# A change to a kernel

A Trainium2 kernel in raw Bass. Each change is traced through the code before it is run; then its result is given, and at the end why.

## The inputs

From the reference program:

~~~python
D_MODEL = 1024
BATCH = 1
SEQ = 512
DEPTH = 2
N_META = 16
D_MIX = D_MODEL
LRU_WIDTH = D_MIX // 2
LRU_HEADS = 8
LRU_HEAD_DIM = LRU_WIDTH // LRU_HEADS
CONV_WIDTH = 4
LRU_C = 8.0
MLA_HEADS = 8
QK_NOPE = 64
QK_ROPE = 32
V_DIM = (D_MIX - LRU_WIDTH) // MLA_HEADS
Q_LORA = 3 * D_MODEL // 8
KV_LORA = D_MODEL // 4
IN_COLS = 2 * LRU_WIDTH + Q_LORA + KV_LORA + QK_ROPE
D_FF = 11 * D_MODEL // 4
ROPE_THETA = 10000.0
Q_BLOCK = 128
EPS = 1e-6
kernel_name = 'hymba_rglru_mla_macaron_sandwich'
~~~

The reference program's inputs, by name, type and shape:

~~~text
x: float32 [1, 512, 1024]
meta_tokens: float32 [16, 1024]
ffn1_pre_g: float32 [2, 1024]
ffn1_w_gate: float32 [2, 1024, 2816]
ffn1_w_up: float32 [2, 1024, 2816]
ffn1_w_down: float32 [2, 2816, 1024]
ffn1_post_g: float32 [2, 1024]
mix_pre_g: float32 [2, 1024]
w_in: float32 [2, 1024, 1696]
lru_conv_w: float32 [2, 4, 512]
lru_conv_b: float32 [2, 512]
lru_w_a: float32 [2, 8, 64, 64]
lru_b_a: float32 [2, 512]
lru_w_x: float32 [2, 8, 64, 64]
lru_b_x: float32 [2, 512]
lru_lambda: float32 [2, 512]
mla_q_norm_g: float32 [2, 384]
mla_w_uq: float32 [2, 384, 768]
mla_kv_norm_g: float32 [2, 256]
mla_w_ukv: float32 [2, 256, 1024]
lru_out_g: float32 [2, 512]
mla_out_g: float32 [2, 512]
w_out: float32 [2, 1024, 1024]
mix_post_g: float32 [2, 1024]
ffn2_pre_g: float32 [2, 1024]
ffn2_w_gate: float32 [2, 1024, 2816]
ffn2_w_up: float32 [2, 1024, 2816]
ffn2_w_down: float32 [2, 2816, 1024]
ffn2_post_g: float32 [2, 1024]
~~~

## The kernel

This version passes the check below. Parts that the changes do not touch are left out, as marked.

~~~python
from contextlib import ExitStack
import numpy as np
import concourse.bass as bass
from concourse import mybir
F32 = mybir.dt.float32
F32R = mybir.dt.float32r
BF16 = mybir.dt.bfloat16
ALU = mybir.AluOpType
ACT = mybir.ActivationFunctionType
AX = mybir.AxisListType
P = 128
EPS = 1e-6
LRU_C = 8.0
N_META = 16
SEQ = 512
T = N_META + SEQ
# ... lines 17 to 20 left out
W = 512
WC = W // P
HEADS = 8
NOPE = 64
ROPE = 32
VD = 64
QL = 384
QC = QL // P
KVL = 256
KVC = KVL // P
ROPE_THETA = 10000.0
RING = 4
MASKED = -1e30
PARAMS = [
    ("ffn1_pre_g", DC), ("ffn1_post_g", DC), ("mix_pre_g", DC), ("mix_post_g", DC),
    ("ffn2_pre_g", DC), ("ffn2_post_g", DC), ("lru_conv_w", CONV * WC), ("lru_conv_b", WC),
    ("lru_b_a", WC), ("lru_b_x", WC), ("lru_lambda", WC), ("mla_q_norm_g", QC),
    ("mla_kv_norm_g", KVC), ("lru_out_g", WC), ("mla_out_g", WC),
]
PCOL = {}
NPAR = 0
# ... lines 42 to 51 stand in the diff
STAT_AFTER = {2: 2, 3: 7}
ACT_ORDER = {
    0: {(0, 0): [("hi", 0)], (0, 3): [("hi", 1)], (0, 8): [("hi", 2)], (1, 1): [("hi", 3)],
        (1, 4): [("pre", 0)]},
    2: {(0, 3): [("out", 6), ("hi", 0)], (0, 6): [("hi", 1)], (0, 8): [("out", 7), ("hi", 2)],
        (1, 2): [("hi", 3)], (1, 4): [("pre", 0)]},
    3: {(-1, 6): [("hi", 0)], (0, 0): [("out", 5)], (0, 3): [("out", 6)], (0, 4): [("hi", 1)],
        (0, 7): [("out", 7)], (0, 8): [("hi", 2)], (1, 1): [("hi", 3)], (1, 3): [("pre", 0)]},
# ... lines 60 to 63 left out
def build_program(nc, a, out, depth, d_ff):
    FC = d_ff // P
    FH = FC // 2
    MAXT = max(FH, DC)
# ... lines 68 to 70 left out
    slot0 = []
# ... lines 72 to 77 left out
    U = {}
# ... lines 79 to 102 left out
    def trimmed(b):
        return b >= NB - 2
    def unit_q(b, hd):
        return U[b, "q"] + hd
    def pair_of(u):
        return PAIR_OF[u]
    def free_for(u):
        return NTH[u] + 1
# ... lines 111 to 116 stand in the diff
        last = DC - 1 - lead
        per = [last + 1 - lead + (k - lead) for k in split]
        first = DC - split[b]
        if m < first:
# ... lines 121 to 126 left out
    def out_slot(b, m):
        return slot0[b] + (S_OUT + m if b % 3 == 1 else 2 * FC + 2 * m + 1)
# ... lines 129 to 134 left out
    with ExitStack() as ctx:
        def sem(name):
            return ctx.enter_context(nc.semaphore(name))
# ... lines 138 to 147 left out
        CH = T * 4
# ... lines 149 to 155 left out
        whi = sb("whi", [P, RING, MAXT * P], F32R)
        wlo = sb("wlo", [P, RING, MAXT * P], F32R)
# ... lines 158 to 161 left out
        consts = sb("consts", [P, NCONST], F32)
# ... lines 163 to 182 left out
        ylh = over("ylh", [P, WC, T], F32R, xr_at)
        gr_at = off[0]
        gr = over("gr", [P, WC, T], F32)
        xc = over("xc", [P, WC, T], F32)
# ... lines 187 to 189 left out
        vt = over("vt", [P, 5, HEADS * VD], F32, xch_at)
# ... lines 191 to 203 left out
        ckvh = over("ckvh", [P, KVC, T], F32R)
        ckvl = over("ckvl", [P, KVC, T], F32R)
        assert 4 * HEADS * VD * 4 + HEADS * VD * 4 <= 2 * QC * CH
        prob = [over(f"prob{i}", [P, T], F32, z_at + c * CH) for i, c in enumerate((0, 1, 3))]
        probT = [over(f"probT{i}", [P, 5 * P], F32, z_at + 4 * CH + i * 5 * P * 4) for i in range(3)]
        prob.append(over("prob3", [P, T], F32, z_at + 4 * CH + 3 * 5 * P * 4))
        assert 5 * CH + 3 * 5 * P * 4 <= (QC + 3 * KVC) * CH
        ropet = [over("ropet0", [P, T], F32, z_at + 2 * CH), over("ropet1", [P, T], F32)]
        kt_of = [sb_at(f"kt{i}", at, [P, 4, T], F32) for i, at in enumerate((xh_at, xl_at))]
        qt_of = [sb_at(f"qt{i}", at + 4 * CH, [P, 4, T], F32) for i, at in enumerate((xh_at, xl_at))]
        f_mix = [sb_at(f"f_mix{i}", at, [P, WC, T], F32) for i, at in enumerate((gr_at, ig_at))]
# ... lines 215 to 223 left out
        def pair(i):
            return ps[:, i * 1024:(i + 1) * 1024]
        ident = consts[:, C_ID:C_ID + P]
        ones = consts[:, C_ONE:C_ONE + P]
# ... lines 228 to 233 stand in the diff
        def toks(t2, trim):
            return t2[:, N_META:T] if trim else t2[:, 0:T]
        def span(trim, s):
            return (N_META + s * (SEQ // 2), SEQ // 2) if trim else (s * HALF, HALF)
        def half(t2, trim, s):
            t0, nt = span(trim, s)
            return t2[:, t0:t0 + nt]
# ... lines 241 to 248 left out
        def bank(u, trim, s):
            c0 = pair_of(u) * 1024 + s * 512
            return ps[:, c0:c0 + span(trim, s)[1]]
# ... lines 252 to 264 left out
        raw_full = [sem(f"raw_full{i}") for i in range(RING)]
        hi_ready = sem("hi_ready")
        lo_ready = sem("lo_ready")
        slots_used = sem("slots_used")
        psum_free = [sem(f"psum_free{i}") for i in range(4)]
# ... lines 270 to 308 left out
        gelu_ready = sem("gelu_ready")
# ... lines 310 to 312 left out
        rs_lru = sem("rs_lru")
        yn_ready = sem("yn_ready")
        ylh_ready = sem("ylh_ready")
# ... lines 316 to 318 left out
        v_mm = sem("v_mm")
# ... lines 320 to 322 left out
        s0_max = sem("s0_max")
# ... lines 324 to 350 left out
        NQ = 4
# ... lines 352 to 361 left out
        def before(e):
            hd, i = e // NQ, e % NQ
            if i == NQ - 1:
                return e - NQ if hd else None
            n = 3 * hd + i - 4
            return n // 3 * NQ + n % 3 if n >= 0 else None
        def score_cols(e):
            c0, nk = place(e), keys_of(e % NQ + 1)
            if e % NQ < NQ - 1:
                return ps[:, c0:c0 + nk]
            return ps[:, c0:c0 + 1024].rearrange("p (a b) -> p a b", a=2)[:, :, 0:HALF]
        def turned_cols(e):
            return ps[:, place(e):place(e) + (e % NQ + 2) * P]
        def meta_turned(c, n):
            return ps[0:N_META, 3 * 512 + c:3 * 512 + c + n]
        def block_of(j):
            return (0, N_META) if j == 0 else (N_META + (j - 1) * P, P)
        def n_meta_layers(l):
            return l
        block = ctx.enter_context(nc.Block())
# ... lines 382 to 388 stand in the diff
                l, s0 = b // 3, slot0[b]
                if b % 3 == 1:
                    for n in range(S_OUT):
                        if n < S_GATE:
                            src = a["w_in"][l, n]
                        elif n == S_GATE:
                            src = a["w_gates"][l]
                        elif n < S_K:
                            src = a["w_in"][l, n - 1]
                        elif n == S_K:
                            src = a["w_k"][l]
                        elif n < S_V:
                            src = a["w_q"][l, n - S_Q]
                        else:
# ... lines 403 to 408 stand in the diff
                            sp.dma_start(ropet[0][:, :], a["rope"][0]).then_inc(rope0_in, 16)
                    with sp.Fori(0, DC // 4) as j:
                        for m in range(4):
                            load(s0 + S_OUT + m, a["w_out"][l, j * 4 + m], j * 4)
                else:
                    name = "ffn1" if b % 3 == 0 else "ffn2"
                    with sp.Fori(0, FC // 2) as j:
# ... lines 416 to 418 left out
                    with sp.Fori(0, DC // 2) as j:
# ... lines 420 to 422 left out
            for s in range(2):
                for k in range(DC):
                    sp.wait_ge(h_ready, seam_n(NB - 1, s, k))
                    sp.dma_start(out[k][:, s * (SEQ // 2):(s + 1) * (SEQ // 2)], half(h[:, k, :], True, s))\
                        .then_inc(out_done, 16)
            sp.wait_ge(out_done, 16 * 2 * DC)
        @block.gpsimd
        def _(pool):
            def lo(n, adv=0):
                pool.wait_ge(hi_ready, n + 1 + adv)
# ... lines 433 to 437 left out
                ins.then_inc(lo_ready, 1)
# ... lines 439 to 466 left out
            for b in range(NB):
                seam(b)
                lo_run(slot0[b] + RING, slot0[b + 1] if b + 1 < NB else NSLOT)
        @block.scalar
        def _(act):
            chain = Chain(act, act_chain)
            act.dma_start(par[:, :, :], a["params"]).then_inc(par_in, 16)
            for i, (s, k0, nk) in enumerate(H_PARTS):
# ... lines 475 to 477 left out
                if i == 0:
                    act.dma_start(consts[:, :], a["consts"]).then_inc(consts_in, 16)
            def tables(i):
                act.add_instruction(mybir.InstLoadActFuncSet(name=nc.get_next_instruction_name(),
                                                             act_func_set_id=i, ins=[], outs=[]))
# ... lines 483 to 488 stand in the diff
                nc.scalar.activation(halves(dst, trim), unit(u, trim), ACT.Ln, scale=1.0 / n,
                                     bias=eps).then_inc(psum_free[pair_of(u)], 1)
                act.wait_ge(psum_free[pair_of(u)], read_out(u))
                return nc.scalar.activation(toks(dst, trim), toks(dst, trim), ACT.Exp, scale=-0.5, bias=bias)
            def rms_ln_half(dst, u, n, trim, s):
                return nc.scalar.activation(half(dst, trim, s), bank(u, trim, s), ACT.Ln, scale=1.0 / n,
                                            bias=eps)
            def operand_half(b, k, s):
                l, trim = b // 3, b > 0 and trimmed(b - 1)
                g = ("ffn1_pre_g", "mix_pre_g", "ffn2_pre_g")[b % 3]
                if b == 0:
                    for i, (hs, k0, _) in enumerate(H_PARTS):
# ... lines 501 to 504 left out
                nc.scalar.activation(half(xh[:, k, :], trim, s), half(h[:, k, :], trim, s), ACT.Copy,
                                     scale=col(g, l, k)).then_inc(xh_ready, 1)
# ... lines 507 to 511 left out
            def rs_pre_half(b, s):
# ... lines 513 to 517 left out
                else:
                    ln.then_inc(psum_free[pair_of(u)], 1)
                    act.wait_ge(psum_free[pair_of(u)], read_out(u))
# ... lines 521 to 524 left out
            def output_chunk(b, m):
                trim, u = trimmed(b), U[b, "out"] + m
                act.wait_ge(slots_used, slot_used(out_slot(b, m)))
# ... lines 528 to 531 left out
                nc.scalar.activation(halves(f(b, m), trim), unit(u, trim), ACT.Copy,
                                     scale=post_gain(b, m)).then_inc(psum_free[pair_of(u)], 1)
            def output_half(b, m, s):
# ... lines 535 to 537 left out
                else:
                    act.wait_ge(slots_used, slot_used(out_slot(b, m)))
# ... lines 540 to 542 left out
                ins = nc.scalar.activation(half(f(b, m), trim, s), bank(u, trim, s), ACT.Copy,
                                           scale=post_gain(b, m))
                if s == 1:
                    ins.then_inc(psum_free[pair_of(u)], 1)
# ... lines 547 to 579 left out
            nc.scalar.activation(small[:, 0:depth * WC], small[:, 0:depth * WC], ACT.Exp,
                                 scale=-1.0).then_inc(setup_exp, 1)
            def ffn(b):
                s0, f0 = slot0[b], (b // 3 * 2 + b % 3 // 2) * FC
                u0, trim = U[b, "gu"], b > 0 and trimmed(b - 1)
                def hidden(m, it=0):
                    adv = it * RING
                    ug = u0 + 2 * m
                    mm = m + 2 * it
                    act.wait_ge(psum_free[pair_of(ug)], read_out(ug) + it)
                    nc.scalar.activation(toks(tmp[2], trim), toks(tmp[0], trim), ACT.Silu).then_inc(silu_ready, 1)
                    hi(s0 + 2 * m + RING, adv)
                    act.wait_ge(hid_ready, f0 + mm + 1)
                    nc.scalar.activation(toks(hidh[:, mm, :], trim), toks(tmp[3], trim),
                                         ACT.Copy).then_inc(hidh_ready, 1)
# ... lines 595 to 607 left out
            def mixer(b):
# ... lines 609 to 611 left out
                for c in range(WC):
                    act.wait_ge(xc_ready, WC * l + c + 1)
                    nc.scalar.activation(xch[:, c, :], xc[:, c, :], ACT.Copy).then_inc(xch_ready, 1)
# ... lines 615 to 617 left out
                for g, dst in enumerate((rg, ig)):
                    for c in range(WC):
# ... lines 620 to 622 left out
                        else:
                            act.wait_ge(slots_used, slot_used(s0 + S_GATE))
                        nc.scalar.activation(halves(dst[:, c, :], False), unit(u, False), ACT.Tanh,
                                             scale=0.5, bias=half_b[:, l, g, c:c + 1])\
                            .then_inc(psum_free[pair_of(u)], 1)
                    hi(s0 + 10 + g)
                for c in range(QC):
                    u = U[b, "cq"] + c
                    act.wait_ge(psum_free[pair_of(u)], read_out(u))
                    nc.scalar.activation(cqh[:, c, :], cq[:, c, :], ACT.Copy,
                                         scale=col("mla_q_norm_g", l, c)).then_inc(cqh_ready, 1)
                for c in range(WC):
                    u = U[b, "gate"] + c
                    A, nA = decay[:, 0, l, c:c + 1], decay[:, 1, l, c:c + 1]
                    act.wait_ge(psum_free[pair_of(u)], read_out(u))
# ... lines 638 to 646 left out
                hi(s0 + 14)
                act.wait_ge(stat_mix, 3 * l + 2)
                inv_rms(tmp[3], U[b, "statkv"], KVL).then_inc(rs_kv, 1)
                for c in range(KVC):
                    act.wait_ge(ckvn_ready, KVC * l + c + 1)
                    nc.scalar.activation(ckvh[:, c, :], ckv[:, c, :], ACT.Copy,
                                         scale=col("mla_kv_norm_g", l, c)).then_inc(ckvh_ready, 1)
                hi(s0 + 15)
                for c in range(WC):
                    act.wait_ge(lru_c, WC * l + c + 1)
                    nc.scalar.activation(rg[:, c, :], rg[:, c, :], ACT.Sqrt, scale=0.25)\
                        .then_inc(lru_root, 1)
                for n in (16, 17, 18):
                    hi(s0 + n)
                act.wait_ge(sel_mm, l + 1)
# ... lines 662 to 672 stand in the diff
                        act.wait_ge(k_mm, (HEADS // 2 - 1) * l + i + 1)
                    else:
                        act.wait_ge(slots_used, slot_used(s0 + S_K))
                    nc.scalar.activation(halves(kt(2 * i)[0:NOPE], False), unit(u, False)[0:NOPE],
                                         ACT.Copy)
                    nc.scalar.activation(halves(kt(2 * i + 1)[NOPE:P], False), unit(u, False)[NOPE:P],
# ... lines 679 to 709 stand in the diff
                    if e >= 2 and copied_by_act((e - 2) % NQ + 1):
                        transposed_copy_act(l, e - 2)
                    if e < ITEMS:
                        E, i = ITEMS * l + e, e % NQ + 1
                        dst = prob[e % 4][:, 0:keys_of(i)] if i < NQ else halves(prob[e % 4], False)
# ... lines 715 to 727 stand in the diff
                        nc.scalar.activation(tmp[i][:, 0:EARLY * VD], osb[:, i, 0:EARLY * VD], ACT.Square,
                                             accum_out=small[:, 24 + i:25 + i]).then_inc(osq_ready, 1)
                        n_sq += 1
                    if i == 0 and not trimmed(b):
                        act.wait_ge(t0_copied, 2 * (n_meta_layers(l) + 1))
                        nc.scalar.activation(rs_in[0:N_META, 0:W], osb0[0:N_META, :], ACT.Square,
                                             accum_out=small[0:N_META, 28:29]).then_inc(osq_ready, 1)
                        n_sq += 1
                        act.wait_ge(osq_ready, n_sq)
                        chain.link(nc.scalar.activation(small[0:N_META, 36:37], small[0:N_META, 28:29],
                                                        ACT.Ln, scale=1.0 / W, bias=eps[0:N_META]))
                        nc.scalar.activation(small[0:N_META, 36:37], small[0:N_META, 36:37],
                                             ACT.Exp, scale=-0.5).then_inc(rs_att0, 1)
                act.wait_ge(o_copied, HEADS * (l + 1))
                for i in range(NQ):
                    nc.scalar.activation(tmp[i][:, EARLY * VD:W], osb[:, i, EARLY * VD:W], ACT.Square,
                                         accum_out=small[:, 60 + i:61 + i]).then_inc(osq_ready, 1)
                act.wait_ge(osum_ready, l + 1)
                chain.link(nc.scalar.activation(small[:, 32:36], small[:, 24:28], ACT.Ln,
                                                scale=1.0 / W, bias=eps))
                nc.scalar.activation(small[:, 32:36], small[:, 32:36], ACT.Exp, scale=-0.5)\
                    .then_inc(rs_att, 1)
                for c in range(WC):
                    act.wait_ge(tr_mm, WC * l + c + 1)
                    pr, g = pair(pair_of(U[b, "tr"] + c)), col("mla_out_g", l, c)
                    if not trimmed(b):
                        nc.scalar.activation(xh[:, WC + c, 0:N_META], pr[:, 512:512 + N_META], ACT.Copy,
                                             scale=g)
# ... lines 756 to 761 left out
            def transposed_copy_act(l, e):
# ... lines 763 to 766 left out
                nc.scalar.activation(probT[e % 3][:, 0:(i + 1) * P], turned_cols(e), ACT.Copy).then_inc(t_act, 1)
# ... lines 768 to 775 left out
        def _(dve):
# ... lines 777 to 858 left out
            def ffn(b):
                s0, f0 = slot0[b], (b // 3 * 2 + b % 3 // 2) * FC
                u0, trim = U[b, "gu"], b > 0 and trimmed(b - 1)
                def hidden(m, it=0):
                    adv, mm = it * RING, m + 2 * it
                    ug, uu = u0 + 2 * m, u0 + 2 * m + 1
                    dve.wait_ge(slots_used, slot_used(s0 + 2 * m) + adv)
                    nc.vector.tensor_tensor(halves(tmp[0], trim), unit(ug, trim), halves(rs_in, trim),
                                            ALU.mult).then_inc(psum_free[pair_of(ug)], 1)
                    dve.wait_ge(slots_used, slot_used(s0 + 2 * m + 1) + adv)
                    nc.vector.tensor_tensor(halves(tmp[1], trim), unit(uu, trim), halves(rs_in, trim),
                                            ALU.mult).then_inc(psum_free[pair_of(uu)], 1)
                    dve.wait_ge(psum_free[pair_of(uu)], read_out(uu) + it)
                    dve.wait_ge(silu_ready, f0 + mm + 1)
                    nc.vector.tensor_tensor(toks(tmp[3], trim), toks(tmp[2], trim), toks(tmp[1], trim),
                                            ALU.mult).then_inc(hid_ready, 1)
                    dve.wait_ge(hidh_ready, f0 + mm + 1)
# ... lines 876 to 887 left out
            def scaled(dst, u, n):
                dve.wait_ge(slots_used, slot_used(n))
                nc.vector.tensor_tensor(halves(dst, False), unit(u, False), halves(rs_in, False),
                                        ALU.mult).then_inc(psum_free[pair_of(u)], 1)
                dve.wait_ge(psum_free[pair_of(u)], read_out(u))
            def mixer(b):
                l, s0 = b // 3, slot0[b]
                dve.wait_ge(rs_pre, 2 * (b + 1))
                dve.wait_ge(slots_used, slot_used(s0))
# ... lines 897 to 923 left out
                def rope_key():
# ... lines 925 to 927 left out
                    dve.wait_ge(slots_used, slot_used(s0 + S_KR))
                    nc.vector.tensor_tensor(halves(tmp[4][0:kr2], False), unit(u, False)[0:kr2],
                                            halves(tmp[4][0:kr2], False), ALU.mult)\
                        .then_inc(psum_free[pair_of(u)], 1)
# ... lines 932 to 945 left out
                for c in range(KVC):
                    dve.wait_ge(ckvh_ready, KVC * l + c + 1)
# ... lines 948 to 962 left out
                def queries(hd):
                    u = unit_q(b, hd)
                    if hd % 2 == 0:
                        dve.wait_ge(q_mm, HEADS // 2 * l + hd // 2 + 1)
                    else:
                        dve.wait_ge(slots_used, slot_used(s0 + S_Q + hd // 2))
                    nc.vector.tensor_tensor(halves(qt(hd), False), unit(u, False),
                                            halves(ropet[hd % 2], False), ALU.mult)\
                        .then_inc(psum_free[pair_of(u)], 1)
                u = U[b, "sel"]
                dve.wait_ge(psum_free[pair_of(u)], read_out(u))
                for i, (p0, p1) in enumerate(((NOPE, P), (0, NOPE))):
                    nc.vector.tensor_copy(kt_of[i][p0:p1, :, :],
                                          tmp[0][p0:p1, :].unsqueeze(1).broadcast_to([NOPE, 4, T]))\
# ... lines 977 to 979 left out
                for c in range(WC):
                    dve.wait_ge(gelu_ready, WC * l + c + 1)
                    nc.vector.tensor_tensor(xc[:, c, :], xc[:, c, :], gr[:, c, :], ALU.mult)\
# ... lines 983 to 988 left out
                    if c > 1:
                        dve.wait_ge(lsum_ready, 3 * l + c - 1)
                    nc.vector.tensor_tensor(ig[:, 0, :], ig[:, 0, :], ig[:, c, :], ALU.add)\
                        .then_inc(lsum_ready, 1)
# ... lines 993 to 1000 stand in the diff
                    dve.wait_ge(ylh_ready, WC * l + c + 1)
# ... lines 1002 to 1012 stand in the diff
                    nc.vector.tensor_reduce(mx, s0p, AX.X, ALU.max).then_inc(s0_max, 1)
                    dve.wait_ge(s0_max, 2 * m0 + 1)
                    nc.vector.tensor_tensor(p0, s0p, mx.unsqueeze(2).broadcast_to([nm, HEADS, nm]),
                                            ALU.subtract).then_inc(s0_max, 1)
                def meta_copy():
                    dve.wait_ge(s0_exp, m0 + 1)
                    chain.link(nc.vector.tensor_reduce(dn, p0, AX.X, ALU.add))
                    dve.wait_ge(t0_mm, m0 + 1)
                    nc.vector.tensor_copy(probT[2][0:nm, 0:P], meta_turned(0, P)).then_inc(t0_copied, 1)
                    chain.link(nc.vector.reciprocal(dn, dn))
                def meta_outputs():
                    dve.wait_ge(o0_mm, m0 + 1)
                    nc.vector.tensor_tensor(
                        osb0[0:nm, :].rearrange("p (h d) -> p h d", h=HEADS),
                        ps[0:nm, 7 * 512:8 * 512].rearrange("p (h d) -> p h d", h=HEADS),
                        dn.unsqueeze(2).broadcast_to([nm, HEADS, VD]), ALU.mult).then_inc(t0_copied, 1)
                def head_out(hd):
                    H = HEADS * l + hd
                    rd = small[:, 56:60]
                    dve.wait_ge(pv_mm, ITEMS * l + NQ * (hd + 1))
                    chain.link(nc.vector.reciprocal(rd, small[:, 16 + NQ * (hd % 2):20 + NQ * (hd % 2)]))
                    nc.vector.tensor_tensor(
# ... lines 1035 to 1042 stand in the diff
                    q = e - 2
                    if 0 <= q < ITEMS and not copied_by_act(q % NQ + 1):
                        Q, i = ITEMS * l + q, q % NQ + 1
                        dve.wait_ge(t_mm, Q + 1)
                        if q >= 3:
# ... lines 1048 to 1053 stand in the diff
                        if e >= 4:
                            dve.wait_ge(prob_ready, E - 3)
# ... lines 1056 to 1065 stand in the diff
                    dve.wait_ge(rs_att0, n_meta_layers(l) + 1)
                    nc.vector.tensor_scalar(osb0[0:N_META, :], osb0[0:N_META, :], small[0:N_META, 36:37],
                                            None, ALU.mult).then_inc(on_ready, 1)
                dve.wait_ge(osq_ready, OSQ * (l + 1) + n_meta_layers(l) + (0 if trimmed(b) else 1))
                nc.vector.tensor_tensor(small[:, 24:28], small[:, 24:28], small[:, 60:64], ALU.add)\
                    .then_inc(osum_ready, 1)
                dve.wait_ge(rs_att, l + 1)
                for c in range(WC):
                    o = osb[:, :, c * P:(c + 1) * P]
                    nc.vector.tensor_tensor(o, o, small[:, 32:36].unsqueeze(2).broadcast_to([P, NQ, P]),
                                            ALU.mult).then_inc(on_ready, 1)
                for c in range(WC):
                    dve.wait_ge(yah_ready, WC * l + c + 1)
                    u = U[b, "tr"] + c
                    pr, g = pair(pair_of(u)), col("mla_out_g", l, c)
                    if not trimmed(b):
                        nc.vector.scalar_tensor_tensor(xl[:, WC + c, 0:N_META], pr[:, 512:512 + N_META], g,
                                                       xh[:, WC + c, 0:N_META].bitcast(F32), ALU.mult,
                                                       ALU.subtract)
                    nc.vector.scalar_tensor_tensor(xl[:, WC + c, N_META:T], pr[:, 0:SEQ], g,
                                                   xh[:, WC + c, N_META:T].bitcast(F32), ALU.mult,
                                                   ALU.subtract).then_inc(psum_free[pair_of(u)], 1)
# ... lines 1088 to 1103 left out
                if b % 3 == 1:
                    mixer(b)
                else:
                    ffn(b)
            seam(NB)
# ... lines 1109 to 1114 stand in the diff
            with pe.Fori(0, WARM_UP // 8):
                for _ in range(8):
                    nc.tensor.matmul(pair(3)[:, 0:P], maskb[:, :], maskb[:, :], start=True, stop=True)
            def mm(o, w, x, start, stop):
                return nc.tensor.matmul(o, w, x, start=start, stop=stop)
            def tile(u, n, t, xhk, xlk, grp, first, last):
                pr, r = pair(pair_of(u)), n % RING
                wh, wl = whi[:, r, t * P:(t + 1) * P], wlo[:, r, t * P:(t + 1) * P]
                for w, x, start, stop in ((wh, xhk, first, False), (wh, xlk, False, False),
                                          (wl, xhk, False, last)):
                    for t0, nt, c0 in grp:
# ... lines 1126 to 1132 stand in the diff
                slot_in(n, adv)
                if not led:
                    unit_free(u, it)
                for k in range(DC):
                    if leads and k == DC - 1:
                        unit_free(u + 1, it)
                    ins = tile(u, n, k, xh[:, k, :], xl[:, k, :], groups(trim), k == 0, k == DC - 1)
                ins.then_inc(slots_used, 1)
            def opening(b, u, n, trim):
                first, second = groups(trim)
                for q in range(3):
                    slot_in(n + q)
                    unit_free(u + q)
# ... lines 1146 to 1156 left out
                for q in range(3):
# ... lines 1158 to 1163 left out
                    ins.then_inc(slots_used, 1)
            def output(b, x, first=0):
                trim, Q = trimmed(b), 1 if b % 3 == 1 else 2
                per = len(x) // Q
                def chunk(m, grp, taking, giving):
# ... lines 1169 to 1171 left out
                    for k in range(len(x)):
# ... lines 1173 to 1180 left out
                        if giving and t == per - 1:
                            ins.then_inc(slots_used, 1)
# ... lines 1183 to 1224 left out
            def mixer(b):
# ... lines 1226 to 1236 left out
                for g in range(2 * WC):
# ... lines 1238 to 1242 left out
                    ins.then_inc(gate_mm if g < 2 * WC - 1 else slots_used, 1)
# ... lines 1244 to 1255 left out
                pe.wait_ge(psum_free[pair_of(ukr)], read_out(ukr))
# ... lines 1257 to 1261 left out
                slot_in(n)
                pe.wait_ge(ckvl_ready, KVC * (l + 1))
                for i in range(HEADS // 2):
                    u = U[b, "k"] + i
                    unit_free(u)
                    for c in range(KVC):
                        ins = tile(u, n, KVC * i + c, ckvh[:, c, :], ckvl[:, c, :], grp, c == 0, c == KVC - 1)
                    ins.then_inc(k_mm if i < HEADS // 2 - 1 else slots_used, 1)
                pe.wait_ge(cql_ready, QC * (l + 1))
                for hd in range(HEADS):
                    u, n = unit_q(b, hd), s0 + S_Q + hd // 2
                    if hd % 2 == 0:
                        slot_in(n)
                    unit_free(u)
                    for c in range(QC):
                        ins = tile(u, n, QC * (hd % 2) + c, cqh[:, c, :], cql[:, c, :], grp,
                                   c == 0, c == QC - 1)
# ... lines 1279 to 1299 stand in the diff
                def turn_back(c):
                    u = ot + c
                    if c < 2:
                        pe.wait_ge(o_copied, HEADS * (l + 1))
                    unit_free(u)
                    pe.wait_ge(on_ready, n_on + c + 1)
                    pr = pair(pair_of(u))
                    if not trimmed(b):
                        nc.tensor.transpose(pr[:, 512:512 + N_META], osb0[0:N_META, c * P:(c + 1) * P],
                                            ident[0:N_META, 0:N_META])
                    for i in range(NQ):
                        ins = nc.tensor.transpose(pr[:, i * P:(i + 1) * P], osb[:, i, c * P:(c + 1) * P], ident)
                    ins.then_inc(tr_mm, 1)
                x = [(ylh[:, k, :], yll[:, k, :]) for k in range(WC)] + \
                    [(xh[:, k, :], xl[:, k, :]) for k in range(WC, DC)]
                def out_part(m, k0, k1):
                    u, n = U[b, "out"] + m, out_slot(b, m)
                    if k0 == 0:
                        slot_in(n)
                        unit_free(u)
                    for k in range(k0, k1):
                        if m == 0 and k >= WC:
                            tr = ot + k - WC
                            pe.wait_ge(psum_free[pair_of(tr)], read_out(tr))
                        ins = tile(u, n, k, x[k][0], x[k][1], groups(trimmed(b)), k == 0, k == DC - 1)
                    if k1 == DC:
                        ins.then_inc(slots_used, 1)
# ... lines 1327 to 1330 left out
                turn_back(1)
                out_part(1, 2, WC)
                turn_back(2)
                turn_back(3)
# ... lines 1335 to 1348 stand in the diff
                    for hd in range(HEADS):
                        o = meta_turned(hd * nm, nm)
                        mm(o, qt(hd)[:, 0:nm], kt(hd)[:, 0:nm], True, False)
                        ins = mm(o, identb[0:nm, 0:nm], maskb[0:nm, 0:nm], False, True)
                    ins.then_inc(s0_mm, 1)
# ... lines 1354 to 1360 stand in the diff
                    pe.wait_ge(t0_copied, 2 * m0 + 1)
                    for hd in range(HEADS):
                        ins = mm(ps[0:nm, 7 * 512 + hd * VD:7 * 512 + (hd + 1) * VD],
                                 probT[2][0:nm, hd * nm:(hd + 1) * nm],
                                 vt[0:nm, 0, hd * VD:(hd + 1) * VD], True, True)
                    ins.then_inc(o0_mm, 1)
                def scores(e):
                    E, hd, i = ITEMS * l + e, e // NQ, e % NQ + 1
                    t0, nk, c = block_of(i)[0], keys_of(i), place(e)
                    if before(e) is not None:
                        copied(before(e))
                    elif e == NQ and not trimmed(b):
                        pe.wait_ge(t0_copied, 2 * m0 + 1)
                    parts = [(0, nk, c)] if i < NQ else [(0, HALF, c), (HALF, HALF, c + 512)]
                    for k0, n, c0 in parts:
                        tail = k0 + n == nk
                        mm(ps[:, c0:c0 + n], qt(hd)[:, t0:t0 + P], kt(hd)[:, k0:k0 + n], True, not tail)
# ... lines 1378 to 1386 left out
                def transposes(e):
                    E, i = ITEMS * l + e, e % NQ + 1
                    pe.wait_ge(prob_ready, E + 1)
                    for j in range(i + 1):
                        k0, c0 = block_of(j)[0], place(e) + j * P
                        ins = nc.tensor.transpose(ps[:, c0:c0 + P], prob[e % 4][:, k0:k0 + P], ident)
                    ins.then_inc(t_mm, 1)
                def outputs(e):
                    hd, i = e // NQ, e % NQ + 1
                    copied(e)
                    if i == 1 and hd >= 2:
                        pe.wait_ge(o_copied, HEADS * l + hd - 1)
                    if e == NQ and not trimmed(b):
# ... lines 1400 to 1419 stand in the diff
                    if e == 3 and not trimmed(b):
                        meta_outputs()
                    if e >= 3:
                        outputs(e - 3)
# ... lines 1424 to 1444 left out
def _consts():
    c = np.zeros((P, NCONST), np.float32)
    c[:, C_ID:C_ID + P] = np.eye(P)
    c[:, C_ONE:C_ONE + P] = 1.0
    for i in range(ROPE):
        for q in range(P // ROPE):
            c[i, C_SEL + q * ROPE + i] = 1.0
# ... lines 1452 to 1457 stand in the diff
    inv = (1.0 / (np.float32(ROPE_THETA) ** (np.arange(0, ROPE, 2, dtype=np.float32) / np.float32(ROPE))))
    ang = np.arange(T, dtype=np.float32)[None, :] * inv.astype(np.float32)[:, None]
    cos, sin = np.cos(ang), np.sin(ang)
    factors = np.concatenate([cos, cos, -sin, sin], axis=0)
    one = np.ones((NOPE, T))
    return np.stack([np.concatenate([one, factors]), np.concatenate([factors, one])]).astype(np.float32)
def kernel(**inputs):
# ... lines 1465 to 1469 left out
    arrays = {"consts": _consts(), "rope": _rope()}
# ... lines 1471 to 1507 left out
~~~

## The check

Each version is built for the chip and then run in the instruction-level simulator with its race detector on. The run must end, and the outputs must be finite and agree with the reference within bounds. A version can fail by a data race, a semaphore race, a deadlock, NaN or inf, wrong values, a read of memory that it has not written, or a refusal by the build. The simulator fills memory that was never written with NaN and refuses most reads of bytes that still belong to an earlier tile.

## Change 1, to the kernel above

~~~diff
--- before.py
+++ after.py
@@ -42,10 +42,12 @@
 for _name, _n in PARAMS:
     PCOL[_name] = NPAR
     NPAR += _n
-C_ID, C_ONE, C_SEL, C_MASK, C_EPS, C_LNS, NCONST = 0, P, 2 * P, 3 * P, 4 * P, 4 * P + 1, 4 * P + 2
+C_ID, C_ONE, C_SEL, C_MASK, C_EPS, C_LNS, C_META, NCONST = (
+    0, P, 2 * P, 3 * P, 4 * P, 4 * P + 1, 4 * P + 2, 4 * P + 3)
 S_XR, S_CQ, S_GATE, S_CKV, S_KR, S_GR, S_K, S_Q, S_V, S_OUT = 0, 4, 7, 8, 10, 11, 15, 16, 20, 21
 MIX_TILES = [DC] * 7 + [2 * WC] + [DC] * 7 + [4 * KVC] + [2 * QC] * 4 + [KVC * 4] + [DC] * DC
 V_UNITS = ((0,), (1, 2), (3, 4))
+LRU_AT = (4, 6, 8)
 EXP_TANH_TABLES, LN_EXP_TABLES, SILU_TABLES = 0, 6, 18
 WARM_UP = 72
 LO_PARTS = 4
@@ -111,6 +113,8 @@
     def read_out(u):
         return NTH[u] + 2
     def slot_used(n):
+        return n + 1 + RING
+    def lo_made(n):
         return n + 1 + RING
     split = [3 if b % 3 == 1 else 2 for b in range(NB)]
     def events(b, m, s, lead):
@@ -228,6 +232,7 @@
         sel = consts[:, C_SEL:C_SEL + P]
         eps = consts[:, C_EPS:C_EPS + 1]
         ln_scale = consts[:, C_LNS:C_LNS + 1]
+        is_meta = consts[:, C_META:C_META + 1]
         def col(name, l, k, p=P):
             c = PCOL[name] + k
             return par[0:p, l, c:c + 1]
@@ -382,7 +387,7 @@
         @block.sync
         def _(sp):
             def load(n, src, adv=0):
-                sp.wait_ge(slots_used, n + 1 + adv)
+                sp.wait_ge(lo_ready, n + 1 + adv)
                 k = tiles[n] * P
                 sp.dma_start(raw[:, n % RING, 0:k], src).then_inc(raw_full[n % RING], 16)
             for b in range(NB):
@@ -403,6 +408,7 @@
                             src = a["w_v"][l]
                         load(s0 + n, src)
                         if n == RING:
+                            sp.wait_ge(slots_used, slot_used(s0 - 1))
                             sp.dma_start(ropet[1][:, :], a["rope"][1]).then_inc(rope1_in, 16)
                         if n == S_K:
                             sp.wait_ge(cql_ready, QC * (l + 1))
@@ -483,6 +489,8 @@
             def hi(n, adv=0):
                 if n < NSLOT:
                     r, k = n % RING, tiles[n] * P
+                    if n >= RING:
+                        act.wait_ge(slots_used, slot_used(n - RING) + adv)
                     act.wait_ge(raw_full[r], 16 * (n // RING + 1) + adv * 4)
                     nc.scalar.activation(whi[:, r, 0:k], raw[:, r, 0:k], ACT.Copy).then_inc(hi_ready, 1)
             def inv_rms(dst, u, n, trim=False, bias=0.0):
@@ -662,11 +670,6 @@
                 u = U[b, "sel"]
                 nc.scalar.activation(halves(tmp[0], False), unit(u, False), ACT.Copy)\
                     .then_inc(psum_free[pair_of(u)], 1)
-                for c in range(WC):
-                    u = U[b, "gr"] + c
-                    act.wait_ge(psum_free[pair_of(u)], read_out(u))
-                    nc.scalar.activation(gr[:, c, :], gr[:, c, :], ACT.Gelu_apprx_tanh)\
-                        .then_inc(gelu_ready, 1)
                 for i in range(HEADS // 2):
                     u = U[b, "k"] + i
                     if i < HEADS // 2 - 1:
@@ -679,31 +682,36 @@
                                          ACT.Copy).then_inc(psum_free[pair_of(u)], 1)
                 hi(s0 + 19)
                 for c in range(WC):
+                    u = U[b, "gr"] + c
+                    act.wait_ge(psum_free[pair_of(u)], read_out(u))
+                    nc.scalar.activation(gr[:, c, :], gr[:, c, :], ACT.Gelu_apprx_tanh)\
+                        .then_inc(gelu_ready, 1)
+                for c in range(WC):
                     act.wait_ge(y_ready, WC * l + c + 1)
                     nc.scalar.activation(ig[:, c, :], xc[:, c, :], ACT.Square).then_inc(ysq_ready, 1)
                 tables(LN_EXP_TABLES)
-                hi(s0 + 20)
+                for n in (20, 21, 22):
+                    hi(s0 + n)
                 act.wait_ge(stat_mix, 3 * l + 3)
                 inv_rms(tmp[4], U[b, "statl"], W).then_inc(rs_lru, 1)
-                for c in range(WC):
-                    act.wait_ge(yn_ready, WC * l + c + 1)
-                    nc.scalar.activation(ylh[:, c, :], xc[:, c, :], ACT.Copy,
-                                         scale=col("lru_out_g", l, c)).then_inc(ylh_ready, 1)
-                for i, blocks in enumerate(V_UNITS):
-                    u = U[b, "v"] + i
+                def values(i):
+                    u, blocks = U[b, "v"] + i, V_UNITS[i]
                     if i < 2:
                         act.wait_ge(v_mm, 2 * l + i + 1)
                     else:
                         act.wait_ge(slots_used, slot_used(s0 + S_V))
                     nc.scalar.activation(vt[:, blocks[0]:blocks[0] + len(blocks), :],
                                          pair(pair_of(u)).rearrange("p (a b) -> p a b", a=2)[:, 0:len(blocks), :],
-                                         ACT.Copy).then_inc(psum_free[pair_of(u)], 1)
-                for n in (21, 22, 23):
-                    hi(s0 + n)
-                if not trimmed(b):
-                    m0 = n_meta_layers(l)
-                    act.wait_ge(s0_max, 2 * m0 + 2)
-                    nc.scalar.activation(prob[3][0:N_META, 0:P], prob[3][0:N_META, 0:P], ACT.Exp)\
+                                         ACT.Copy, scale=is_meta if i == 0 else 1.0).then_inc(psum_free[pair_of(u)], 1)
+                def lru_hi(c):
+                    act.wait_ge(yn_ready, WC * l + c + 1)
+                    nc.scalar.activation(ylh[:, c, :], xc[:, c, :], ACT.Copy,
+                                         scale=col("lru_out_g", l, c)).then_inc(ylh_ready, 1)
+                hi(s0 + 23)
+                values(0)
+                def meta_exp():
+                    act.wait_ge(s0_max, 2 * n_meta_layers(l) + 2)
+                    nc.scalar.activation(prob[2][0:N_META, 0:P], prob[2][0:N_META, 0:P], ACT.Exp)\
                         .then_inc(s0_exp, 1)
                 n_sq = OSQ * l + n_meta_layers(l)
                 for e in range(ITEMS + 2):
@@ -715,13 +723,20 @@
                         act.wait_ge(max_ready, E + 1)
                         if e >= 4:
                             act.wait_ge(t_mm, E - 3)
-                        elif e == 3 and not trimmed(b):
+                        elif e == 2 and not trimmed(b):
                             act.wait_ge(t0_mm, n_meta_layers(l) + 1)
                         nc.scalar.activation(dst, score_cols(e), ACT.Exp, bias=small[:, 8 + e % 4:9 + e % 4],
                                              accum_out=small[:, 16 + e % 8:17 + e % 8])\
                             .then_inc(prob_ready, 1)
+                    if e == 1:
+                        values(1)
+                        if not trimmed(b):
+                            meta_exp()
+                        values(2)
                     if e == 3:
                         hi(s0 + 24)
+                    if 0 <= e - LRU_AT[1] < WC:
+                        lru_hi(e - LRU_AT[1])
                     i = e - (ITEMS - NQ)
                     if 0 <= i < NQ:
                         act.wait_ge(o_copied, HEADS * l + EARLY)
@@ -993,8 +1008,8 @@
                 queries(5)
                 queries(6)
                 queries(7)
-                dve.wait_ge(rs_lru, l + 1)
-                for c in range(WC):
+                def lru_norm(c):
+                    dve.wait_ge(rs_lru, l + 1)
                     nc.vector.tensor_tensor(xc[:, c, :], xc[:, c, :], tmp[4][:, :], ALU.mult)\
                         .then_inc(yn_ready, 1)
                 def lru_lo(c):
@@ -1002,11 +1017,9 @@
                     nc.vector.scalar_tensor_tensor(yll[:, c, :], xc[:, c, :], col("lru_out_g", l, c),
                                                    ylh[:, c, :].bitcast(F32), ALU.mult,
                                                    ALU.subtract).then_inc(yll_ready, 1)
-                for c in range(WC - 1):
-                    lru_lo(c)
                 m0, nm = n_meta_layers(l), N_META
                 mx, dn = small[0:nm, 40:48], small[0:nm, 48:56]
-                p0 = prob[3][0:nm, 0:P].rearrange("p (h k) -> p h k", h=HEADS)
+                p0 = prob[2][0:nm, 0:P].rearrange("p (h k) -> p h k", h=HEADS)
                 def meta_maxima():
                     s0p = meta_turned(0, P).rearrange("p (h k) -> p h k", h=HEADS)
                     dve.wait_ge(s0_mm, m0 + 1)
@@ -1035,8 +1048,6 @@
                         osb[:, :, hd * VD:(hd + 1) * VD],
                         pair(3)[:, (hd % 2) * 512:(hd % 2) * 512 + NQ * VD].rearrange("p (i d) -> p i d", i=NQ),
                         rd.unsqueeze(2).broadcast_to([P, NQ, VD]), ALU.mult).then_inc(o_copied, 1)
-                if not trimmed(b):
-                    meta_maxima()
                 for e in range(ITEMS + 3):
                     if e == 4 and not trimmed(b):
                         meta_outputs()
@@ -1048,6 +1059,8 @@
                             dve.wait_ge(pv_mm, Q - 2)
                         nc.vector.tensor_copy(probT[q % 3][:, 0:(i + 1) * P], turned_cols(q))\
                             .then_inc(t_dve, 1)
+                    if e == 2 and not trimmed(b):
+                        meta_copy()
                     if e < ITEMS:
                         E, i = ITEMS * l + e, e % NQ + 1
                         dve.wait_ge(s_mm, E + 1)
@@ -1056,10 +1069,12 @@
                         nc.vector.tensor_reduce(small[:, 8 + e % 4:9 + e % 4], score_cols(e),
                                                 AX.X if i < NQ else AX.XY, ALU.max,
                                                 negate=True).then_inc(max_ready, 1)
-                    if e == 2 and not trimmed(b):
-                        meta_copy()
-                    if e == 5:
-                        lru_lo(WC - 1)
+                    if e == 1 and not trimmed(b):
+                        meta_maxima()
+                    if 0 <= e - LRU_AT[0] < WC:
+                        lru_norm(e - LRU_AT[0])
+                    if 0 <= e - LRU_AT[2] < WC:
+                        lru_lo(e - LRU_AT[2])
                     if e >= 3 and (e - 3) % NQ == NQ - 1:
                         head_out((e - 3) // NQ)
                 if not trimmed(b):
@@ -1109,6 +1124,7 @@
         @block.tensor
         def _(pe):
             pe.sem_inc(slots_used, RING)
+            pe.sem_inc(lo_ready, RING)
             for i in range(4):
                 pe.sem_inc(psum_free[i], 1)
             pe.wait_ge(zeros_ready, 1)
@@ -1126,7 +1142,7 @@
                         ins = mm(pr[:, c0:c0 + nt], w, x[:, t0:t0 + nt], start, stop)
                 return ins
             def slot_in(n, adv=0):
-                pe.wait_ge(lo_ready, n + 1 + adv)
+                pe.wait_ge(lo_ready, lo_made(n) + adv)
             def unit_free(u, it=0):
                 pe.wait_ge(psum_free[pair_of(u)], free_for(u) + it)
             def product(u, n, trim, adv=0, it=0, led=False, leads=False):
@@ -1279,21 +1295,7 @@
                     ins.then_inc(slots_used if hd % 2 else q_mm, 1)
                 pe.wait_ge(lsum_ready, 3 * (l + 1))
                 partition_sum(U[b, "statl"], False, [ig[:, 0, :]], stat_mix)
-                n = s0 + S_V
-                slot_in(n)
-                r = n % RING
-                for i, blocks in enumerate(V_UNITS):
-                    u = U[b, "v"] + i
-                    unit_free(u)
-                    for q, block in enumerate(blocks):
-                        t0 = block_of(block)[0]
-                        o = pair(pair_of(u))[:, q * 512:(q + 1) * 512]
-                        for c in range(KVC):
-                            wv = slice(c * W, (c + 1) * W)
-                            mm(o, ckvh[:, c, t0:t0 + P], whi[:, r, wv], c == 0, False)
-                            mm(o, ckvh[:, c, t0:t0 + P], wlo[:, r, wv], False, False)
-                            ins = mm(o, ckvl[:, c, t0:t0 + P], whi[:, r, wv], False, c == KVC - 1)
-                    ins.then_inc(v_mm if i < 2 else slots_used, 1)
+                values(b, 0)
                 attention(b)
                 ot = U[b, "tr"]
                 n_on = WC * l + n_meta_layers(l) + (0 if trimmed(b) else 1)
@@ -1335,14 +1337,27 @@
                 out_part(0, WC, DC)
                 out_part(1, WC, DC)
                 output(b, x, 2)
+            def values(b, i):
+                n, u = slot0[b] + S_V, U[b, "v"] + i
+                slot_in(n)
+                r = n % RING
+                unit_free(u)
+                for q, block in enumerate(V_UNITS[i]):
+                    t0 = block_of(block)[0]
+                    o = pair(pair_of(u))[:, q * 512:(q + 1) * 512]
+                    for c in range(KVC):
+                        wv = slice(c * W, (c + 1) * W)
+                        mm(o, ckvh[:, c, t0:t0 + P], whi[:, r, wv], c == 0, False)
+                        mm(o, ckvh[:, c, t0:t0 + P], wlo[:, r, wv], False, False)
+                        ins = mm(o, ckvl[:, c, t0:t0 + P], whi[:, r, wv], False, c == KVC - 1)
+                ins.then_inc(v_mm if i < 2 else slots_used, 1)
             def attention(b):
                 l = b // 3
                 def read(u):
                     pe.wait_ge(psum_free[pair_of(u)], read_out(u))
-                for hd in range(HEADS // 2, HEADS):
-                    read(unit_q(b, hd))
+                for i in range(HEADS // 2):
+                    read(U[b, "k"] + i)
                 read(U[b, "statl"])
-                read(U[b, "v"])
                 pe.wait_ge(krope_ready, 2 * (l + 1))
                 m0, nm = n_meta_layers(l), N_META
                 def meta_scores():
@@ -1354,7 +1369,7 @@
                 def meta_transposes():
                     pe.wait_ge(s0_exp, m0 + 1)
                     for hd in range(HEADS):
-                        ins = mm(meta_turned(hd * nm, nm), prob[3][0:nm, hd * nm:(hd + 1) * nm],
+                        ins = mm(meta_turned(hd * nm, nm), prob[2][0:nm, hd * nm:(hd + 1) * nm],
                                  ident[0:nm, 0:nm], True, True)
                     ins.then_inc(t0_mm, 1)
                 def meta_outputs():
@@ -1400,20 +1415,27 @@
                         pe.wait_ge(t0_copied, 2 * m0 + 2)
                     c0 = (hd % 2) * 512 + (i - 1) * VD
                     for j in range(i + 1):
-                        kn = block_of(j)[1]
-                        ins = mm(pair(3)[:, c0:c0 + VD], probT[e % 3][0:kn, j * P:(j + 1) * P],
-                                 vt[0:kn, j, hd * VD:(hd + 1) * VD], j == 0, j == i)
+                        ins = mm(pair(3)[:, c0:c0 + VD], probT[e % 3][:, j * P:(j + 1) * P],
+                                 vt[:, j, hd * VD:(hd + 1) * VD], j == 0, j == i)
                     ins.then_inc(pv_mm, 1)
-                if not trimmed(b):
-                    meta_scores()
                 for e in range(ITEMS + 3):
-                    if e == 2 and not trimmed(b):
-                        meta_transposes()
+                    if e == 2:
+                        values(b, 1)
+                        read(U[b, "v"])
+                        if not trimmed(b):
+                            for hd in range(HEADS):
+                                read(unit_q(b, hd))
+                            meta_scores()
+                        values(b, 2)
+                        if not trimmed(b):
+                            meta_transposes()
                     if 2 <= e < ITEMS + 2:
                         transposes(e - 2)
                     if e == NQ - 1:
                         read(U[b, "v"] + 1)
                     if e < ITEMS:
+                        if e % NQ == 0:
+                            read(unit_q(b, e // NQ))
                         scores(e)
                     if e == NQ - 1:
                         read(U[b, "v"] + 2)
@@ -1452,6 +1474,7 @@
             c[ROPE + i, C_SEL + q * ROPE + i] = 1.0
     c[:, C_MASK:C_MASK + P] = np.triu(np.full((P, P), MASKED), 1)
     c[:, C_EPS] = EPS
+    c[0:N_META, C_META] = 1.0
     c[:, C_LNS] = -0.5 * np.log(NOPE + ROPE)
     return c
 def _rope():
~~~

### Trace

1. Hunks in order.
- Constants: `C_META` is added, `NCONST` grows by one fp32, `LRU_AT = (4, 6, 8)`.
- `lo_made(n)` returns n+5.
- `is_meta` is a [P,1] view of `consts`.
- SP `load` waits on `lo_ready` instead of `slots_used`. The `ropet[1]` DMA gains a wait on `slots_used`.
- ACT `hi` gains a wait on `slots_used`.
- ACT mixer: Gelu moves behind the K copies. `hi` 21 to 23 move. V copies split, with the `is_meta` scale on unit 0. The `ylh` copies and the meta exp go into the item loop, and meta uses `prob[2]`.
- DVE: `lru_norm`, `lru_lo`, `meta_maxima` and `meta_copy` move.
- PE: `lo_ready` += 4 at the start. `slot_in` uses `lo_made`. V units are split, reads change, meta work moves to e==2, and outputs contract over 128 rows.
- `_consts` fills `C_META`.

2. Ring counts. `lo_ready` is 4 plus the number of finished lo's. `load(0)` needs 1 and `load(3)` needs 4, both met by `pe.sem_inc(lo_ready, RING)`. `load(4)` needs 5, so lo(0) is done. lo(0) waits on hi(0) through `pool.wait_ge(hi_ready, n + 1 + adv)`, so both readers of `raw[0]` are finished. In general n+1 means lo(n-4) is done, and `adv` shifts both sides equally.

3. Is `whi`/`wlo` still protected? `hi(4)` waits for slots_used ≥ slot_used(0) = 5. Starting from 4, that is PE's use of slot 0. lo(4) writes `wlo[0]` only after hi_ready 5, so it inherits the order. `slot_in(0)` waits for 5 = 4+1 lo's. Correct.

4. Semaphore race on `lo_ready`, which both PE and Pool now increment? Pool's first increment needs hi(0), which needs raw_full, which needs `load(0)`, which needs lo_ready ≥ 1, and only PE's increment can give that. The two incrementers are ordered, and no wait can be met by either one in exchange.

5. Rope DMAs. For `ropet[1]` the old load of s0+4 implied that slot s0 was used; now `slot_used(s0 - 1)` holds only that slot s0-1 was used. That covers PE's reads of the preceding block's operands. `ropet[1]` lies after `ckvl` in the overlay. What the FFN keeps there is in lines left out, so a reader other than PE cannot be excluded. `ropet[0]` still waits for `cql_ready`, after which `cq[2]` has been consumed by the cql computation.

6. ACT order against PE. K copies wait on `k_mm`. The preceding `gr` units are freed by DVE's multiply (`scaled`), not by Gelu, and `sel` is freed by ACT just before, so the Gelu move makes no cycle there. hi(19) needs the K slot used, and PE gets there. hi(20), hi(21) and hi(22) need Q slots s0+16, 17 and 18. Later Q units need DVE's `queries`, which depend at most on gelu and squares that ACT has already issued. The stat follows all Q. hi(23) needs s0+19, done before the stat. hi(24) needs the V slot, and ACT itself waited for that at e==1 in `values(2)`.

7. The delayed V units keep `ckvh`/`ckvl` live; do `prob`/`probT` overwrite them? The assertion's `(QC + 3 * KVC) * CH` suggests cq, ckv, ckvh, ckvl from `z_at`. With CH = 2112, `ckvh` would be 10560–14784 and `ckvl` 14784–19008. `probT` covers 8448–16128 and `prob[3]` 16128–18240, so they overlap. `prob[0]`, `prob[1]` and `prob[2]` are at chunks 0, 1 and 3, outside both. Item 0's copy into `probT[0]` waits for t_mm, issued by PE after `values(b, 2)` at e==2. `meta_copy` into `probT[2]` waits for `t0_mm`, likewise afterwards. The first write of `prob[3]` waits for max 4, hence scores(3), hence after the V matmuls. The Trainium skill's tensor engine page states that matmuls complete in program order. This closes, and it explains the move of meta to `prob[2]`.

8. `prob[2]` reuse. DVE writes it after `s0_mm`; ACT exponentiates after s0_max = 2·m0+2; PE reads it and increments `t0_mm`. ACT's item 2 waits on `t0_mm`. DVE also sums `p0`: does exp(2) race that? `meta_copy` now stands before the item-2 reduction, and the sum is in `chain.link`, ahead of max_ready 3, which exp(2) needs. Closed.

9. Loop rendezvous for layer 0. PE e=0,1: scores. PE e=2: values 1, read v0, read all q, meta scores, values 2, then wait for s0_exp. ACT e=1: exp(1), values(1), meta exp, values(2). DVE e=1: max(1), then `meta_maxima` on s0_mm. s0_mm needs no later ACT or DVE work, and meta exp stands before `values(2)` in ACT. PE then does meta transposes, transposes(0) and scores(2). DVE e=2: a possible copy on t_mm 1, meta_copy on t0_mm, then max(2). ACT e=2: possible copy, then exp(2) on max 3 and t0_mm. No cycle. In trimmed layer 1 the meta links drop out.

10. PSUM. `place` is left out. Old reads put `v+1` in front of the wide item 3 and `v+2` in front of outputs in pair 3. Meta is at bank 3, pair 1. `before` reuses four narrow places, which fits banks 0–3. Then items 0 and 1 use pair 0, covered by `read(U[b, "statl"])`. Item 2 and meta use pair 1, after the read of v0. `scores(3)` follows read v+1; `meta_outputs` and `outputs(0)` follow read v+2. `scores(4)` waits on t0_copied.

11. Query and key data: all four K units are read before the loop. Head hd's query is read at e = 4·hd, with hd = 0, 1 … 7 at e = 28; meta reads all eight first. Each qt is complete before use.

12. Outputs with 128 rows at j=0. `probT` rows 16–127 hold keys 16–127, which j≥1 counts as well. Are they counted twice? V unit 0 multiplied 128 tokens (`ckvh[:, c, t0:t0 + P]`), and `scale=is_meta` zeroes rows 16–127 of `vt[:,0,:]`. Finite times zero adds nothing. At item i=1, 144 keys exist, so all 128 turned columns are written. A per-partition scale on Copy is a legal ACT operand. `c[0:N_META, C_META] = 1.0` supplies the 16 ones and the array starts as zeros.

13. LRU work. Norm c runs on DVE at e=4+c, ylh on ACT at 6+c, lo on DVE at 8+c. DVE e=8 waits for ACT e=6, which needs DVE e=4 and 6. For c=3 the trips are 7, 9 and 11. The xc read-after-write on DVE passes through yn_ready and ylh_ready. `tmp[4]` has no visible overwrite, since the squares in the loop use tmp[0..3] and, for meta, `rs_in`. `xc` now lives past `head_out(0)` at e=6; if `osb` overlaid `xc` this would break. The declaration of `osb` is left out, and nothing printed places it there.

14. Names and space: PE `values` is defined before `mixer` is called, and ACT's is local. One extra column adds 4 bytes per partition.

15. Weighing. Every traced count and order closes. The riskiest new access is the late read of `ckvh`/`ckvl` under `probT`, closed by `values(b, 2)` standing before `transposes(0)` and by the t_mm and t0_mm waits. What remains is the unseen overlays of `osb` and `ropet1`, either of which could show as a race or a refused read. The forecast is a pass.

Verdict before the run: it passes the check (chance of passing: 77 in 100).

### Result

The version passed the check. It also gave the right result on a Trainium2 chip.

## Why change 1 passed

A near version read memory that it had not written, or went out of bounds:

~~~text
RuntimeError: Attempt to read data for sbuf tensor ckvl_90 (id: 47) accessed memory that's potentially conflicting with
  - prob3_97 (line 144, 
~~~

From that version to this one:

~~~diff
--- before.py
+++ after.py
@@ -712,5 +712,5 @@
                 def meta_exp():
                     act.wait_ge(s0_max, 2 * n_meta_layers(l) + 2)
-                    nc.scalar.activation(prob[3][0:N_META, 0:P], prob[3][0:N_META, 0:P], ACT.Exp)\
+                    nc.scalar.activation(prob[2][0:N_META, 0:P], prob[2][0:N_META, 0:P], ACT.Exp)\
                         .then_inc(s0_exp, 1)
                 n_sq = OSQ * l + n_meta_layers(l)
@@ -724,5 +724,5 @@
                         if e >= 4:
                             act.wait_ge(t_mm, E - 3)
-                        elif e == 3 and not trimmed(b):
+                        elif e == 2 and not trimmed(b):
                             act.wait_ge(t0_mm, n_meta_layers(l) + 1)
                         nc.scalar.activation(dst, score_cols(e), ACT.Exp, bias=small[:, 8 + e % 4:9 + e % 4],
@@ -1020,5 +1020,5 @@
                 m0, nm = n_meta_layers(l), N_META
                 mx, dn = small[0:nm, 40:48], small[0:nm, 48:56]
-                p0 = prob[3][0:nm, 0:P].rearrange("p (h k) -> p h k", h=HEADS)
+                p0 = prob[2][0:nm, 0:P].rearrange("p (h k) -> p h k", h=HEADS)
                 def meta_maxima():
                     s0p = meta_turned(0, P).rearrange("p (h k) -> p h k", h=HEADS)
@@ -1060,4 +1060,6 @@
                         nc.vector.tensor_copy(probT[q % 3][:, 0:(i + 1) * P], turned_cols(q))\
                             .then_inc(t_dve, 1)
+                    if e == 2 and not trimmed(b):
+                        meta_copy()
                     if e < ITEMS:
                         E, i = ITEMS * l + e, e % NQ + 1
@@ -1070,6 +1072,4 @@
                     if e == 1 and not trimmed(b):
                         meta_maxima()
-                    if e == 2 and not trimmed(b):
-                        meta_copy()
                     if 0 <= e - LRU_AT[0] < WC:
                         lru_norm(e - LRU_AT[0])
@@ -1370,5 +1370,5 @@
                     pe.wait_ge(s0_exp, m0 + 1)
                     for hd in range(HEADS):
-                        ins = mm(meta_turned(hd * nm, nm), prob[3][0:nm, hd * nm:(hd + 1) * nm],
+                        ins = mm(meta_turned(hd * nm, nm), prob[2][0:nm, hd * nm:(hd + 1) * nm],
                                  ident[0:nm, 0:nm], True, True)
                     ins.then_inc(t0_mm, 1)
~~~

The riskiest point is scratch memory laid over `ckvh`/`ckvl`, which V now reads late. At e==2, PE issues `meta_scores()` before `values(b, 2)`. Once `s0_mm` fires, DVE's subtraction can write `p0` while PE still reads `ckvl`.

In the near version `p0` was `prob[3]`, at `z_at + 4 * CH + 3 * 5 * P * 4`, which is offset 16128. If `ckvl` starts seven chunks after `z_at`, as the assertion suggests, it spans 14784 to 19008. The write of 128 fp32 then covers tokens 336 to 463 of its first chunk. `values(b, 2)` reads tokens 272 to 527. The message names exactly `ckvl` and `prob3`; the instruction pair is likely this one.

The deciding rule comes from the code's overlay and the message: bytes still to be read under one name may not be written under another. `p0 = prob[2]...` uses chunk 3, outside both operands. Before the change, all V products stood ahead of `attention(b)`, so `prob[3]` was safe.

Moving the scratch comes with two more changes. Item 2's exp now waits on `t0_mm` through `elif e == 2`. `meta_copy()` sums `p0` ahead of the item-2 reduction whose `max_ready` releases that exp. `probT` stays safe because its first writes wait for `t_mm` or `t0_mm`, both after `values(b, 2)`.

The trace in hindsight. The forecast was right. Step 7 decided it, with step 8: the byte ranges 14784–19008 and 16128–18240 recount correctly, the overlap is the one the message names, and the move to `prob[2]` is explained. Checked steps: none that bears on the result is false. Step 7 inferred the positions of `ckvh`/`ckvl` from the assertion, and the message confirms the `ckvl`/`prob3` overlap. Step 5 rested on left-out users of `ropet[1]`, step 10 on the left-out `place`, and step 13 on the left-out declaration of `osb`. The simulator pass and the correct chip result leave no failure observed from these doubts; the overlays themselves remain unprinted.

To carry over. When matmuls are delayed into a loop that uses scratch laid over their operands, compare the byte range of every scratch write released before the last delayed read. If the scratch then moves to another buffer, recheck that buffer's next writer against all of its readers, on each engine.
